# A change to a kernel

A Trainium2 kernel in raw Bass. Each change is traced through the code before it is run; then its result is given, and at the end why.

## The inputs

From the reference program:

~~~python
D_MODEL = 1024
BATCH = 1
SEQ = 1024
DEPTH = 1
DEC_BATCH = 1
DEC_SEQ = 64
PAST_LEN = 1024
CHUNK = 64
QUERY_BLOCK = 128
MIX_WIDTH = D_MODEL
RET_HEADS = 4
RET_HEAD_DIM = MIX_WIDTH // 2 // RET_HEADS
RET_WIDTH = RET_HEADS * RET_HEAD_DIM
RET_ROPE_THETA = 10000.0
ATT_HEADS = 8
ATT_HEAD_DIM = (MIX_WIDTH - RET_WIDTH) // ATT_HEADS
ATT_WIDTH = ATT_HEADS * ATT_HEAD_DIM
ATT_KV_HEADS = 2
ATT_ROT_DIM = ATT_HEAD_DIM // 4
ATT_ROPE_THETA = 500000.0
IDX_HEADS = 8
IDX_DIM = 64
IDX_ROT_DIM = IDX_DIM // 4
MAX_TOPK = 256
NORM_EPS = 1e-6
SPLIT_SIZES = (RET_WIDTH, RET_WIDTH, RET_WIDTH, RET_WIDTH,
               ATT_WIDTH, ATT_KV_HEADS * ATT_HEAD_DIM, ATT_KV_HEADS * ATT_HEAD_DIM, ATT_WIDTH,
               IDX_HEADS * IDX_DIM, IDX_DIM, IDX_HEADS)
D_IN = sum(SPLIT_SIZES)
SPLIT_POINTS = tuple(sum(SPLIT_SIZES[:i + 1]) for i in range(len(SPLIT_SIZES) - 1))
kernel_name = "hybrid_retention_dsa_stream_step"
_drawn_inputs = setup_inputs
def setup_inputs(seed: int = 0) -> dict:
    key = jax.random.key(seed)
    ks = jax.random.split(key, 11)
    f32 = jnp.float32
    return {
        'x_prompt': jax.random.normal(ks[0], (BATCH, SEQ, D_MODEL), f32),
        'x_sample': jax.random.normal(ks[1], (DEC_BATCH, DEC_SEQ, D_MODEL), f32),
        'state_ret': 0.05 * jax.random.normal(ks[2], (DEPTH, DEC_BATCH, RET_HEADS, RET_HEAD_DIM, RET_HEAD_DIM), f32),
        'cache_k': jax.random.normal(ks[3], (DEPTH, DEC_BATCH, PAST_LEN, ATT_KV_HEADS, ATT_HEAD_DIM), f32),
        'cache_v': jax.random.normal(ks[4], (DEPTH, DEC_BATCH, PAST_LEN, ATT_KV_HEADS, ATT_HEAD_DIM), f32),
        'cache_kidx': jax.random.normal(ks[5], (DEPTH, DEC_BATCH, PAST_LEN, IDX_DIM), f32),
        'norm_g': 1.0 + 0.05 * jax.random.normal(ks[6], (DEPTH, D_MODEL), f32),
        'w_in': jax.random.normal(ks[7], (DEPTH, D_MODEL, D_IN), f32) * (D_MODEL ** -0.5),
        'ret_gn_g': 1.0 + 0.05 * jax.random.normal(ks[8], (DEPTH, RET_WIDTH), f32),
        'w_out': jax.random.normal(ks[9], (DEPTH, MIX_WIDTH, D_MODEL), f32) * (MIX_WIDTH ** -0.5),
        'final_g': 1.0 + 0.05 * jax.random.normal(ks[10], (D_MODEL,), f32),
    }
def setup_inputs(seed=0):
    import zlib
    import numpy as np
    out = dict(_drawn_inputs(seed))
    spreads = {}
    factors = {'ret_gn_g': 3.006, 'cache_k': 2.672}
    for name, (base, spread) in spreads.items():
        noise = np.random.default_rng([zlib.crc32(name.encode()), seed]).standard_normal(out[name].shape)
        drawn = base * np.exp(spread * noise) if base else spread * noise
        out[name] = __import__('jax').numpy.asarray(drawn.astype(out[name].dtype))
    for name, factor in factors.items():
        out[name] = (out[name] * factor).astype(out[name].dtype)
    return out
~~~

## The kernel

This version passes the check below. Parts that the changes do not touch are left out, as marked.

~~~python
from contextlib import ExitStack
from math import erf, sqrt
import numpy as np
import concourse.bass as bass
from concourse import mybir
F32 = mybir.dt.float32
F32R = mybir.dt.float32r
BF16 = mybir.dt.bfloat16
ALU = mybir.AluOpType
ACT = mybir.ActivationFunctionType
AX_X = mybir.AxisListType.X
P = 128
D = 1024
KD = D // P
SEQ, DEC, PAST = 1024, 64, 1024
CHUNK = 64
NT = SEQ // P
TILES = NT + 1
SAMPLE = NT
RH, RD = 4, 128
AH, HD, KVH = 8, 64, 2
# ... lines 22 to 26 left out
BW = 512
# ... lines 28 to 45 left out
def groups_of(t):
# ... lines 47 to 53 stand in the diff
    order, last, exps = scores(0) + scores(1) + [("exp", 0, 0)], None, 1
# ... lines 55 to 79 left out
PRODUCTS = 3 * KD
def index_order(t):
    order, steps, done = [], [("index", h, c) for h in range(heads_of(t)) for c in range(len(chunks_of(t)))], 0
    spread = -(-len(steps) * 3 // 4)
    for i, step in enumerate(steps):
        order.append(step)
        if i < spread and t != SAMPLE:
# ... lines 87 to 93 stand in the diff
    if t == SAMPLE:
        order += [("fold", 0, c) for c in range(len(chunks_of(t)))]
# ... lines 96 to 103 stand in the diff
def normal_quantile(share):
# ... lines 105 to 125 left out
    first = (m < DEC) & (n < 2 * DEC)
# ... lines 127 to 151 left out
def hybrid_stream_step(nc, x_prompt, x_sample, state_ret, cache_k, cache_v, cache_kidx, norm_g, w_in,
# ... lines 153 to 155 left out
    xp, xs = x_prompt[0], x_sample[0]
# ... lines 157 to 165 left out
    ks_out, vs_out, is_out = (a[0, 0] for a in (k_s, v_s, kidx_s))
# ... lines 167 to 172 stand in the diff
            size = int(np.prod(shape[1:])) * (2 if dt == BF16 else 4)
            where = place if at is None else at
            t = nc.alloc_sbuf_tensor_at(name, shape, dt, offset=where[0])
            where[0] += (size + 31) // 32 * 32
            return t
        SLOTS = 4
# ... lines 179 to 182 left out
        at = [where_slots + (SLOTS - 1) * w_bytes]
        early = [sb(f"early{g}", [P, EARLY, BW], at=at) for g in range(2)]
        at = [where_slots + (2 * SLOTS - 1) * w_bytes]
        early += [sb(f"early{g}", [P, EARLY, BW], at=at) for g in range(2, 4)]
        STAGES = 3
# ... lines 188 to 200 left out
# ... lines 201 to 206 stand in the diff
        NK = PAST + DEC
        kT = sb("kT", [P, KVH, NK], F32R)
        kiT_hi, kiT_lo = (sb(f"kiT_{x}", [P, NK], F32R) for x in ("hi", "lo"))
# ... lines 210 to 233 left out
        at = [phase_start]
# ... lines 235 to 240 left out
        state_s = sb("state_s", [P, RH, RD], at=at)
# ... lines 242 to 247 left out
        mT_hi, mT_lo = (sb(f"mT_{x}", [P, KD, P], F32R, at=at) for x in ("hi", "lo"))
# ... lines 249 to 254 left out
        def sem(name):
            return ctx.enter_context(nc.semaphore(name))
        const_in = sem("const_in")
        x_in = sem("x_in")
# ... lines 259 to 266 left out
# ... lines 267 to 272 stand in the diff
# ... lines 273 to 306 left out
        turn = [0]
        def take(key, b=None):
            if b is None:
                b = turn[0] % (NB - 1)
                turn[0] += 1
            use[key] = (b, uses[b])
            uses[b] += 1
# ... lines 314 to 317 left out
        def take_attention(t):
# ... lines 319 to 326 stand in the diff
                    take((*step, t))
            take(("attended", t), NB - 1)
        def take_rows(t):
            for s in ("iq", "kv"):
                take((s, "A", t))
# ... lines 332 to 338 stand in the diff
# ... lines 339 to 353 left out
            for name, banks in (("turn_ci", 2 * (t == NT - 1)), ("turn_ck", 4 * (t == SAMPLE))):
                for b in range(banks):
# ... lines 356 to 374 stand in the diff
        def of(key):
            return bank[bank_use(key)[0]]
        def wait_filled(eng, key):
            b, n = bank_use(key)
            eng.wait_ge(filled[b], n + 1)
        def wait_drained(eng, key):
            b, n = bank_use(key)
            eng.wait_ge(drained[b], n + 1)
# ... lines 383 to 386 left out
        def fills(key):
# ... lines 388 to 416 stand in the diff
# ... lines 417 to 437 left out
        def turned_heads(t, key, r=slice(0, P)):
# ... lines 439 to 441 left out
        def packed(t, dst, half, r=slice(0, P)):
# ... lines 443 to 447 left out
# ... lines 448 to 471 stand in the diff
                 + [(None, "ci", 0), (None, "ck", 0), (None, "ck", 1)]
                 + slot_items(0, "rk") + slot_items(2, "rv") + slot_items(1, "rg")
                 + slot_items(3, "ag") + slot_items(0, "wo0") + slot_items(2, "wo1"))
        COLS = {"iq": [(C_IQ, 0, BW)], "kv": [(C_IK, 0, HD), (C_AK, HD, 2 * KVH * HD), (C_IW, HD + 2 * KVH * HD, IH)],
                "aq": [(C_AQ, 0, BW)], "rq": [(C_RQ, 0, BW)], "rk": [(C_RK, 0, BW)], "rv": [(C_RV, 0, BW)],
                "rg": [(C_RG, 0, BW)], "ag": [(C_AG, 0, BW)], "wo0": [(0, 0, BW)], "wo1": [(BW, 0, BW)]}
        item_no = {(w, k): i for i, (_, w, k) in enumerate(items)}
# ... lines 479 to 490 left out
        for slot, w, k in items:
# ... lines 492 to 497 left out
        SLOT = {w: slot for slot, w, _ in items}
        WIDTH = {w: sum(c[2] for c in COLS[w]) for w in COLS}
# ... lines 500 to 507 left out
        def _(sp):
            def load(i):
                slot, w, k = items[i]
                buf, (done, _) = raw(i), staged[i]
                if i >= N_EARLY + STAGES:
                    slot2, w2, k2 = items[i - STAGES]
                    if slot2 is None:
                        sp.wait_ge(doubled, DOUBLED[w2, k2])
                    else:
                        sp.wait_ge(w_split, split_no[w2, k2])
                if w == "ci":
                    sp.dma_start(buf[:].rearrange("p (b d) -> p b d", d=HD), ic).then_inc(done, 16)
                elif w == "ck":
                    sp.dma_start(buf[:].rearrange("p (b n) -> p b n", n=P), kc[:, 4 * k:4 * k + 4, :])\
                      .then_inc(done, 16)
                else:
                    rows = wo_rows if w.startswith("wo") else w_rows
                    for src, dst, n in COLS[w]:
                        sp.dma_start(buf[:, dst:dst + n], rows[:, k, src:src + n]).then_inc(done, 16)
            def load_early(w):
                for k in range(0, KD, EARLY):
                    i = item_no[w, k]
                    if i >= 4 * EARLY:
                        _, w2, k2 = items[i - 3 * EARLY - 1]
                        sp.wait_ge(w_split, split_no[w2, k2])
# ... lines 533 to 555 stand in the diff
            sp.dma_start(fold_t[:], fold).then_inc(const_in, 16)
# ... lines 557 to 625 stand in the diff
                    mm = pe.transpose(of(key)[:, j * P:(j + 1) * P], rows[:, j * P:(j + 1) * P], ident[:])
                mm.then_inc(*fills(key))
            def turn_heads(key, row, heads):
# ... lines 629 to 631 left out
                mm.then_inc(*fills(key))
# ... lines 633 to 644 left out
            def index(t):
# ... lines 646 to 651 left out
                for kind, h, c in index_order(t):
                    if kind == "aq":
# ... lines 654 to 660 stand in the diff
# ... lines 661 to 676 left out
            def between(name, t):
# ... lines 678 to 681 left out
                elif name == "turn":
# ... lines 683 to 690 stand in the diff
                if t == SAMPLE:
                    for b in range(4):
                        wait_drained(pe, ("turn_ck", b))
                for kind, h, n in attention_order(t):
# ... lines 695 to 715 left out
                    else:
# ... lines 717 to 727 left out
                        if last:
                            if h == heads_of(t) - 1:
                                mm.then_inc(*fills(("attended", t)))
                            else:
                                mm.then_inc(value_done, 1)
# ... lines 733 to 739 stand in the diff
# ... lines 740 to 752 left out
            def retain(t, st, ahead, first=False):
# ... lines 754 to 781 left out
                wait_drained(pe, ("scores", "R", t))
                key = ("out", "R", t)
                wait_free(pe, key)
                for h in range(RH):
                    out = of(key)[:, h * RD:(h + 1) * RD]
                    pe.matmul(out, rqdT[:, h, :], st[:, h, :], start=True, stop=False)
                    mm = pe.matmul(out, rsT[:, h, :], rv_row[:, h, :], start=False, stop=True)
# ... lines 789 to 822 stand in the diff
                    if t_last and half == 0:
                        turn_mixed(SAMPLE)
# ... lines 825 to 832 stand in the diff
                i = item_no[w, k]
# ... lines 834 to 841 left out
            def hi(key, dst, src=None):
                wait_filled(act, key)
                act.copy(dst, of(key)[:] if src is None else src).then_inc(hi_ready, 1)
# ... lines 845 to 847 left out
            def square_x(t):
                act.wait_ge(x_in, 32 * (t + 1))
# ... lines 850 to 853 left out
            def hi_queries(name, t, dst):
# ... lines 855 to 866 stand in the diff
# ... lines 867 to 922 left out
            for w in ("iq", "kv"):
# ... lines 924 to 930 stand in the diff
# ... lines 931 to 935 left out
            for t in range(TILES):
# ... lines 937 to 965 left out
                else:
# ... lines 967 to 973 stand in the diff
                        hi(("turn_ci", half), kiT_hi[:, half * BW:(half + 1) * BW])
# ... lines 975 to 996 left out
            def square(t):
# ... lines 998 to 1001 left out
                for h in range(RH):
                    ins = act.activation(ro[:, h, :], of(key)[:, h * RD:(h + 1) * RD], ACT.Square,
# ... lines 1004 to 1029 stand in the diff
            for k in range(4):
                round_w("wo0", k)
            def gates(t):
                for half, name in enumerate(("rg", "ag")):
                    key = (name, "O", t)
                    wait_filled(act, key)
                    if not (isinstance(t, int) and t == 0):
                        act.wait_ge(mixed_ready, 2 * t - 1 + half)
                    act.activation(gate[:, half * BW:(half + 1) * BW], of(key)[:], ACT.Silu)\
                       .then_inc(*drains(key))
            def hi_mixed(t):
                for half in range(2):
# ... lines 1042 to 1061 stand in the diff
        def _(dve):
# ... lines 1063 to 1071 left out
            def mean_square(rows, no):
                for half in range(2):
                    ins = dve.bn_stats(stats[:, half, :], rows[:, half * BW:(half + 1) * BW])
                ins.then_inc(stat_done, 1)
                parts = stats[:].rearrange("p a (b c) -> p (a b) c", c=3)
                dve.wait_ge(stat_done, STAT * no + 1)
                dve.tensor_tensor(mean2[:], parts[:, :, 1], parts[:, :, 1], ALU.mult).then_inc(stat_done, 1)
                dve.wait_ge(stat_done, STAT * no + 2)
                dve.scalar_tensor_tensor(out=mean2[:], in0=parts[:, :, 2], scalar=4.0 / D, in1=mean2[:],
                                         op0=ALU.mult, op1=ALU.add).then_inc(stat_done, 1)
                dve.wait_ge(stat_done, STAT * no + 3)
                dve.tensor_reduce(mean_sq[:, 0:1], mean2[:], AX_X, ALU.add).then_inc(stat_done, 1)
# ... lines 1084 to 1094 stand in the diff
                dve.tensor_tensor(dst, of(key)[:] if src is None else src, hi.bitcast(F32), ALU.subtract)\
                   .then_inc(*drains(key))
            def lo_below(t, key, half):
                r = slice(HD, P)
                lo(key, hi_no(*key), packed(t, iqT, half, r), packed(t, iqT, half, r), turned_heads(t, key, r))
# ... lines 1100 to 1109 stand in the diff
                steps[0] += 1
                ins.then_inc(topk_step, 1)
                dve.wait_ge(topk_step, steps[0])
            def add_index(t):
# ... lines 1114 to 1120 stand in the diff
                    key = ("index", h, c, t)
# ... lines 1122 to 1171 left out
            def choose(t):
# ... lines 1173 to 1179 left out
                with dve.If(off > 0):
# ... lines 1181 to 1183 left out
                    with dve.Fori(0, TOPK // 8):
# ... lines 1185 to 1187 left out
                        dve.match_replace(work[:, 0:n], top8[:], work[:, 0:n], TAKEN).then_inc(whole_step, 1)
# ... lines 1189 to 1197 stand in the diff
                    s = slice(t * P, t * P + (DEC if t == SAMPLE else P))
                    n = s.stop - s.start
                    dve.wait_ge(hi_ready, hi_no("turn_kv", "A", t))
# ... lines 1201 to 1207 left out
            def attend(t):
# ... lines 1209 to 1243 left out
                dve.tensor_tensor(ao[:, 0:heads * HD].rearrange("p (h d) -> p h d", d=HD),
                                  of(key)[:, 0:heads * HD].rearrange("p (h d) -> p h d", d=HD),
# ... lines 1246 to 1259 stand in the diff
            for t in range(TILES):
# ... lines 1261 to 1319 left out
            def retain(t, st, length):
                key = ("kv", "R", t)
                wait_filled(dve, key)
                wait_filled(dve, ("out", "R", t))
                for h in range(RH):
                    ins = dve.scalar_tensor_tensor(out=st[:, h, :], in0=st[:, h, :],
                                                   scalar=float(np.exp(LOG_GAMMA[h] * length)),
                                                   in1=of(key)[:, h * RD:(h + 1) * RD], op0=ALU.mult, op1=ALU.add)
                ins.then_inc(*drains(key))
                key = ("out", "R", t)
                dve.wait_ge(squared, t + 1)
                dve.tensor_scalar(group_sq[:], group_sq[:], 1.0 / RD, EPS, ALU.mult, ALU.add).then_inc(ms_ready, 1)
                dve.wait_ge(rstd_ready, power_no("retained", t) + 1)
                for h in range(RH):
                    ins = dve.scalar_tensor_tensor(out=ro[:, h, :], in0=of(key)[:, h * RD:(h + 1) * RD],
                                                   scalar=rstd[:, h:h + 1], in1=gn_t[:, h * RD:(h + 1) * RD],
                                                   op0=ALU.mult, op1=ALU.mult)
                ins.then_inc(*drains(key))
# ... lines 1338 to 1383 stand in the diff
                    s = slice(half_ * BW, (half_ + 1) * BW)
# ... lines 1385 to 1391 left out
            def output(t):
# ... lines 1393 to 1401 left out
                dve.wait_ge(rstd_ready, power_no("y", t) + 1)
                dve.scalar_tensor_tensor(out=y_row[:], in0=y_row[:], scalar=rstd[:, 0:1], in1=fg_t[:],
# ... lines 1404 to 1423 stand in the diff
# ... lines 1424 to 1429 left out
        def _(pool):
            def power(no, width):
                pool.wait_ge(ms_ready, no + 1)
                src = mean_sq[:, 1:2] if width == 1 else group_sq[:]
                pool.tensor_tensor(rstd[:, 0:width], src, cst[:, 8:9].broadcast_to([P, width]), ALU.pow)\
                    .then_inc(rstd_ready, 1)
# ... lines 1436 to 1506 left out
            def double(what, half, row, free):
                i = item_no[what, half]
                pool.wait_ge(*staged[i])
                wait_filled(pool, free)
                pool.tensor_copy(row[:], raw(i)[:].rearrange("p (b d) -> p b d", d=HD).unsqueeze(2)
                                 .broadcast_to([P, AH, 2, HD])).then_inc(doubled, 1)
# ... lines 1513 to 1527 left out
            for t in range(TILES):
# ... lines 1529 to 1535 left out
                if t + 1 < TILES:
                    rotate_iq(t + 1)
# ... lines 1538 to 1544 stand in the diff
                if t == NT - 1:
# ... lines 1546 to 1552 stand in the diff
            store_attended(SAMPLE)
            pool.wait_ge(ao_stored, AO_STORES)
            for dst, src in ((dec_t, decay), (dec_s, decay_sample), (start_t, from_start)):
                pool.dma_start(dst[:].rearrange("p h n -> p (h n)"), src).then_inc(r_const_in, 16)
            pool.dma_start(gn_t[:], gn_row.broadcast_to([P, BW]))\
                .then_inc(r_const_in, 16)
            pool.dma_start(state_s[:], state_ret[0, 0].rearrange("h d e -> d h e")).then_inc(r_const_in, 16)
# ... lines 1560 to 1574 left out
            def store_ro(t):
                wait_drained(pool, ("out", "R", t))
                pool.dma_start(ret_mem[bass.ds(t * P, P), :], ro[:].rearrange("p h d -> p (h d)"))\
# ... lines 1578 to 1590 stand in the diff
            retain_tile(0)
# ... lines 1592 to 1598 stand in the diff
            wait_drained(pool, ("kv", "R", NT - 1))
            pool.dma_start(ret_p[0, 0].rearrange("h d e -> d h e"), state[:]).then_inc(state_stored, 16)
            decay_queries(SAMPLE)
            def load_mix(t):
# ... lines 1603 to 1614 stand in the diff
                    pool.dma_start(y_sample[0], y_row[0:DEC, :]).then_inc(y_stored, 16)
                else:
# ... lines 1617 to 1623 stand in the diff
            pool.dma_start(ret_s[0, 0].rearrange("h d e -> d h e"), state_s[:]).then_inc(state_stored, 16)
            finish(0)
# ... lines 1626 to 1633 stand in the diff
_INS = ["x_prompt", "x_sample", "state_ret", "cache_k", "cache_v", "cache_kidx", "norm_g", "w_in", "ret_gn_g",
# ... lines 1635 to 1652 left out
~~~

## The check

Each version is built for the chip and then run in the instruction-level simulator with its race detector on. The run must end, and the outputs must be finite and agree with the reference within bounds. A version can fail by a data race, a semaphore race, a deadlock, NaN or inf, wrong values, a read of memory that it has not written, or a refusal by the build. The simulator fills memory that was never written with NaN and refuses most reads of bytes that still belong to an earlier tile.

## Change 1, to the kernel above

~~~diff
--- before.py
+++ after.py
@@ -47,7 +47,7 @@
     blocks = [(b, min(P, keys_of(t) - b * P)) for b in range(-(-keys_of(t) // P))]
     return [blocks[i:i + 4] for i in range(0, len(blocks), 4)]
 BETWEEN_HEADS = {1: "kv", 5: "turn"}
-LATE = {(NT - 1, 1): ("aq", SAMPLE), (NT - 1, 2): ("x", TILES)}
+LATE = {(NT - 1, 1): ("aq", SAMPLE)}
 def attention_order(t):
     scores = lambda h: [("score", h, c) for c in range(len(chunks_of(t)))]
     groups = range(len(groups_of(t)))
@@ -87,7 +87,7 @@
             upto = PRODUCTS * (i + 1) // spread
             order.append(("aq", done, upto))
             done = upto
-        if i == spread // 2:
+        if i == spread // 2 and t != SAMPLE:
             order.append(("scale", t + 1, 0))
         if i == spread and t != SAMPLE:
             order.append(("x", t + 1, 0))
@@ -96,8 +96,6 @@
     return order
 def index_steps(t):
     return [step[1:] for step in index_order(t) if step[0] == "index"]
-def x_of(t):
-    return ("A", t) if t < TILES else ("R", 0)
 SMALL = 28 + 2 * TILES
 def searched(t):
     return keys_of(t) > TOPK
@@ -167,6 +165,7 @@
     ks_out, vs_out = (a.rearrange("t h d -> t (h d)") for a in (ks_out, vs_out))
     att_mem = nc.dram_tensor("attended", (TILES * P, BW), F32).ap()
     ret_mem = nc.dram_tensor("retained", (TILES * P, BW), F32).ap()
+    xT_mem = nc.dram_tensor("turned_x", (TILES * P, 2, D), F32).ap()
     with ExitStack() as ctx:
         place = [(nc.sbuf_base + 63) // 32 * 32]
         def sb(name, shape, dt=F32, at=None):
@@ -201,6 +200,8 @@
         x_rstd = sb("x_rstd", [P, 1])
         xin = sb("xin", [P, D])
         x_heads = xin[:].rearrange("p (h a d) -> p h a d", a=2, d=HD)
+        at = [place[0]]
+        xT_raw = sb("xT_raw", [P, 2, KD, P], at=at)
         xT_hi = sb("xT_hi", [P, KD, P], F32R)
         xT_lo = sb("xT_lo", [P, KD, P], F32R)
         phase_start = place[0]
@@ -267,6 +268,9 @@
         ms_ready = sem("ms_ready")
         rstd_ready = sem("rstd_ready")
         xn_ready = sem("xn_ready")
+        xT_stored = sem("xT_stored")
+        xT_in = [sem(f"xT_in{half}") for half in range(2)]
+        xT_half_used = sem("xT_half_used")
         hi_ready = sem("hi_ready")
         rowed = sem("rowed")
         rope_step = sem("rope_step")
@@ -319,8 +323,6 @@
             for step in attention_order(t):
                 if step[:2] == ("between", "turn"):
                     take_turned(step[2])
-                elif step[:2] == ("between", "x"):
-                    take_x(step[2])
                 elif step[0] == "between" and step[1] != "weights":
                     take((step[1], "A", step[2]))
                 elif step[0] in ("score", "turn"):
@@ -332,7 +334,7 @@
             take_turned(t)
         def take_x(t):
             for half in range(2):
-                take((f"x{half}", *x_of(t)))
+                take((f"x{half}", "A", t))
         take_x(0)
         take_rows(0)
         for t in range(TILES):
@@ -356,19 +358,14 @@
                     take((name, b))
         take_attention(SAMPLE)
         base_r = list(uses)
-        for b in (3, 4):
-            base_r[b] -= 1
-        R_BANK = {"q": (0, 0), "k": (1, 0), "v": (2, 0), "x0": (3, 0), "x1": (4, 0), "turn_q": (5, 0),
-                  "turn_k": (6, 0), "kv": (6, 1), "scores": (7, 0), "out": (7, 1)}
-        R_USES = [1, 1, 1, 1, 1, 1, 2, 2]
-        base_o = [b + TILES * u for b, u in zip(base_r, R_USES)]
-        O_BANK = {"rg": 0, "ag": 1, "y1": 2, "x0": 3, "x1": 4, "turn0": 5, "turn1": 6, "y0": 7}
+        R_BANK = {"q": 0, "k": 1, "v": 2, "kv": 3, "out": 4, "turn_q": 5, "turn_k": 6, "scores": 7}
+        base_o = [b + TILES for b in base_r]
+        O_BANK = {"rg": 0, "ag": 1, "y1": 2, "turn0": 5, "turn1": 6, "y0": 7}
         def bank_use(key):
             if isinstance(key[-1], int) and key in use:
                 return use[key]
             if key[-2:-1] == ("R",):
-                b, k = R_BANK[key[0]]
-                return b, base_r[b] + key[-1] * R_USES[b] + k
+                return R_BANK[key[0]], base_r[R_BANK[key[0]]] + key[-1]
             if key[-2:-1] == ("O",):
                 return O_BANK[key[0]], base_o[O_BANK[key[0]]] + key[-1]
             raise KeyError(key)
@@ -388,29 +385,21 @@
             return filled[bank_use(key)[0]], 1
         def drains(key):
             return drained[bank_use(key)[0]], 1
-        R_HI, O_HI = 2, 4
         hi_a = ("turn_iq0", "turn_iq1", "turn_kv")
         hi_order = [(s, 0) for s in ("x0", "x1", *hi_a)]
         for t in range(TILES):
-            hi_order += [(s, t + 1) for s in ("x0", "x1") + hi_a * (t + 1 < TILES)]
+            hi_order += [(s, t + 1) for s in ("x0", "x1", *hi_a) if t + 1 < TILES]
             hi_order += [("turn_aq0", t), ("turn_aq1", t)]
             if t == NT - 1:
                 hi_order += [("ci0", t), ("ci1", t)]
             if t == SAMPLE:
                 hi_order += [(f"ck{b}", t) for b in range(4)]
-        hi_at = {(s, *x_of(t)): i + 1 for i, (s, t) in enumerate(hi_order)}
-        n = len(hi_order) - 2
-        hi_r = n
-        hi_o = hi_r + R_HI * TILES
+        hi_at = {(s, "A", t): i + 1 for i, (s, t) in enumerate(hi_order)}
+        hi_o = len(hi_order)
         def hi_no(s, phase, t):
             if isinstance(t, int) and (s, phase, t) in hi_at:
                 return hi_at[s, phase, t]
-            if phase == "R":
-                return hi_r + t * R_HI + {"x0": 1, "x1": 2}[s]
-            half = int(s[-1])
-            if s.startswith("x"):
-                return hi_o + half + (2 * t + 1 if isinstance(t, int) and t < 2 else O_HI * t - 1)
-            return hi_o + half + (O_HI * t + 3 if isinstance(t, int) and t == SAMPLE else O_HI * t + 5)
+            return hi_o + int(s[-1]) + 2 * t + 1
         index_no, group_no, value_no, n, v = {}, {}, {}, 0, 0
         for t in range(TILES):
             for h, c in index_steps(t):
@@ -448,24 +437,13 @@
         def aq_roped(t):
             return 2 * t + 2
         def stat_no(what, t):
-            if what == "y":
-                return 18 + t if isinstance(t, int) and t >= NT - 1 else 12 + 2 * t
-            if what == "O":
-                return 9 + t if isinstance(t, int) and t < 2 else 7 + 2 * t
-            return t
+            return 1 + t if what == "y" else t
         def power_no(what, t):
-            if what == "y":
-                return 27 + t if isinstance(t, int) and t >= NT - 1 else 21 + 2 * t
-            if what == "O":
-                return 16 + 2 * t
-            if what == "retained":
-                return 3 + 2 * t
-            if what == "R":
-                return t if isinstance(t, int) and t < 2 else 2 * t - 2
-            return t
+            return {"A": 0, "retained": 1, "y": 1 + TILES}[what] + t
+        def spill_no(phase, t):
+            return t + (TILES if phase == "O" else 0)
         R_CONSTS = 16 * 5
         AO_STORES = 16 * (NT + 4)
-        NORM = {"A": 0, "R": TILES, "O": 2 * TILES}
         def slot_items(slot, what):
             return [(slot, what, k) for k in range(KD)]
         items = (slot_items(0, "iq") + slot_items(1, "kv") + slot_items(2, "aq") + slot_items(3, "rq")
@@ -533,23 +511,38 @@
                     for src, dst, n in COLS[w]:
                         sp.dma_start(early[i // EARLY % 4][:, :, dst:dst + n], w_rows[:, k:k + EARLY, src:src + n])\
                           .then_inc(staged[i][0], 16)
-            def load_x(phase, t, wait=True):
-                if wait:
-                    prev = {"A": None, "R": ("x1", "A", SAMPLE), "O": ("x1", "R", SAMPLE)}[phase]
-                    if not (isinstance(t, int) and t == 0):
-                        prev = ("x1", phase, t - 1)
-                    if prev:
-                        wait_filled(sp, prev)
+            def load_x(t):
+                if t:
+                    wait_filled(sp, ("x1", "A", t - 1))
                 for half in range(2):
-                    src = xs if isinstance(t, int) and t == SAMPLE else xp[bass.ds(t * P + half * DEC, DEC), :]
+                    src = xs if t == SAMPLE else xp[t * P + half * DEC:t * P + (half + 1) * DEC, :]
                     sp.dma_start(xin[half * DEC:(half + 1) * DEC, :], src).then_inc(x_in, 16)
+            def store_turned(t):
+                wait_drained(sp, ("x1", "A", t))
+                sp.dma_start(xT_mem[t * P:(t + 1) * P, :, :], xT_raw[:].rearrange("p a k n -> p a (k n)"))\
+                  .then_inc(xT_stored, 16)
+            def load_turned(phase, t):
+                for half in range(2):
+                    if isinstance(t, int) and (phase, t) == ("R", 0):
+                        if half == 0:
+                            wait_filled(sp, ("aq", "A", SAMPLE))
+                            sp.wait_ge(xT_stored, 16 * TILES)
+                    elif half == 0:
+                        sp.wait_ge(xT_half_used, spill_no(phase, t))
+                    elif isinstance(t, int) and t == 0:
+                        wait_filled(sp, ("v", "R", SAMPLE))
+                    else:
+                        wait_filled(sp, ("v" if phase == "R" else "ag", phase, t - 1))
+                    s = slice(half * BW, (half + 1) * BW)
+                    sp.dma_start(xT_raw[:].rearrange("p a k n -> p a (k n)")[:, :, s],
+                                 xT_mem[bass.ds(t * P, P), :, s]).then_inc(xT_in[half], 16)
             def load_y(t):
                 if not (isinstance(t, int) and t == 0):
                     sp.wait_ge(y_stored, 16 * t)
                 for half in range(2):
                     src = xs if isinstance(t, int) and t == SAMPLE else xp[bass.ds(t * P + half * DEC, DEC), :]
                     sp.dma_start(y_row[half * DEC:(half + 1) * DEC, :], src).then_inc(y_in, 16)
-            load_x("A", 0)
+            load_x(0)
             sp.dma_start(cst[:], small).then_inc(const_in, 16)
             sp.dma_start(g_in[:], norm_g).then_inc(const_in, 16)
             sp.dma_start(ident[:], identity).then_inc(const_in, 16)
@@ -557,69 +550,76 @@
             sp.dma_start(rope_t[:], rope_att.rearrange("p (t n) -> p t n", n=2 * ROT)).then_inc(const_in, 16)
             load_early("iq")
             load_early("kv")
-            load_x("A", 1)
+            load_x(1)
             load_early("aq")
             for k in range(STAGES):
                 load(item_no["rq", k])
+            store_turned(0)
             for t in range(2, TILES):
-                load_x("A", t)
+                load_x(t)
                 for i in {4: (27, 28), 5: (29, 30), 6: (31,), 7: (32, 33, 34)}.get(t, ()):
                     load(i)
-            load_x("R", 0)
-            for i in range(item_no["rk", 0], item_no["rg", STAGES]):
+                store_turned(t - 1)
+            store_turned(SAMPLE)
+            for i in range(item_no["rk", 0], item_no["rk", STAGES]):
                 load(i)
-            wait_filled(sp, ("turn_ck", 3))
-            load_x("R", 1)
-            load_x("R", 2)
+            load_turned("R", 0)
+            for i in range(item_no["rk", STAGES], item_no["rg", STAGES]):
+                load(i)
+            load_turned("R", 1)
             for k in range(STAGES, KD):
                 load(item_no["rg", k])
-            with sp.Fori(3, NT) as t:
-                load_x("R", t)
-            load_x("R", SAMPLE)
-            load_x("O", 0)
+            with sp.Fori(2, TILES) as t:
+                load_turned("R", t)
+            load_turned("O", 0)
             for k in range(KD):
                 load(item_no["ag", k])
-            load_x("O", 1)
             load_y(0)
-            for k in range(KD):
+            for k in range(KD - 1):
                 load(item_no["wo0", k])
-            load_x("O", 2)
+            load_turned("O", 1)
+            load(item_no["wo0", KD - 1])
             for k in range(KD):
                 load(item_no["wo1", k])
-            with sp.Fori(3, NT) as t:
-                load_x("O", t)
+            load_turned("O", 2)
+            with sp.Fori(3, TILES) as t:
                 load_y(t - 2)
-            load_x("O", SAMPLE)
-            for t in (NT - 2, NT - 1, SAMPLE):
+                load_turned("O", t)
+            for t in (NT - 1, SAMPLE):
                 load_y(t)
         @block.tensor
         def _(pe):
-            def turn_x(phase, t):
-                pe.wait_ge(xn_ready, NORM[phase] + t + 1)
+            def turn_x(t):
+                pe.wait_ge(xn_ready, t + 1)
                 for half in range(2):
-                    key = (f"x{half}", phase, t)
+                    key = (f"x{half}", "A", t)
                     wait_free(pe, key)
                     for j in range(4):
                         k = 4 * half + j
                         mm = pe.transpose(of(key)[:, j * P:(j + 1) * P], xin[:, k * P:(k + 1) * P], ident[:])
                     mm.then_inc(*fills(key))
-            def product(key, slot, width, hi, lo, w=None, part=(0, PRODUCTS), x=None):
+            def product(key, slot, width, hi, lo, w=None, part=(0, PRODUCTS), x=None, last=False):
                 if part[0] == 0:
                     wait_free(pe, key)
                 out = of(key)[:, 0:width]
                 for i in range(*part):
                     k, which = i // 3, i % 3
                     if x and which == 0 and k % 4 == 0:
-                        wait_drained(pe, (f"{x[0]}{k // 4}", *x[1:]))
+                        if x[0] == "spill":
+                            pe.wait_ge(xT_in[k // 4], 16 * (x[1] + 1))
+                        else:
+                            wait_drained(pe, (f"{x[0]}{k // 4}", *x[1:]))
                     if w and which == 0:
                         pe.wait_ge(w_split, split_no[w, k])
                     mm = pe.matmul(out, (lo if which == 2 else hi)[:, k, :],
                                    (w_lo if which == 1 else w_hi)[slot][:, k, 0:width],
                                    start=(i == 0), stop=(i == PRODUCTS - 1))
+                    if last and i == PRODUCTS // 2 - 1:
+                        mm.then_inc(xT_half_used, 1)
                 if part[1] == PRODUCTS:
                     mm.then_inc(*fills(key))
-            def project(name, w, phase, t, first, part=(0, PRODUCTS), x=None):
-                product((name, phase, t), SLOT[w], WIDTH[w], xT_hi, xT_lo, w if first else None, part, x)
+            def project(name, w, phase, t, first, part=(0, PRODUCTS), x=None, last=False):
+                product((name, phase, t), SLOT[w], WIDTH[w], xT_hi, xT_lo, w if first else None, part, x, last)
             def turn_rows(key, rows, n):
                 wait_free(pe, key)
                 for j in range(n):
@@ -654,7 +654,7 @@
                         project("aq", "aq", "A", t, t == 0, (h, c))
                         continue
                     if kind == "x":
-                        turn_x(*x_of(t + 1))
+                        turn_x(t + 1)
                     if kind == "fold":
                         a, b = chunks_of(t)[c]
                         wait_drained(pe, ("index", heads_of(t) - 1, c, t))
@@ -683,8 +683,6 @@
                     turn_a(t)
                 elif name == "aq":
                     project("aq", "aq", "A", t, False)
-                elif name == "x":
-                    turn_x(*x_of(t))
             def attend(t):
                 for half in range(2):
                     wait_drained(pe, (f"turn_aq{half}", "A", t))
@@ -733,7 +731,7 @@
                         else:
                             mm.then_inc(value_done, 1)
             pe.wait_ge(const_in, 80)
-            turn_x("A", 0)
+            turn_x(0)
             for name in ("iq", "kv", "turn"):
                 between(name, 0)
             for t in range(TILES):
@@ -789,34 +787,30 @@
                 mm.then_inc(*fills(key))
                 ahead[2]()
             def project_r(name, t, first=False):
-                project(name, f"r{name}", "R", t, first, x=("x", "R", t) if name == "q" else None)
+                project(name, f"r{name}", "R", t, first, x=("spill", spill_no("R", t)) if name == "q" else None,
+                        last=(name == "v"))
             def retain_tile(t, first=False):
                 retain(t, state, (lambda: project_r("q", t + 1), lambda: project_r("k", t + 1),
                                   lambda: project_r("v", t + 1)), first)
             for name in "qkv":
                 project_r(name, 0, True)
-            turn_x("R", 1)
             retain_tile(0, True)
-            turn_x("R", 2)
-            with pe.Fori(1, NT - 1) as t:
+            with pe.Fori(1, NT) as t:
                 retain_tile(t)
-                turn_x("R", t + 2)
-            retain_tile(NT - 1)
-            turn_x("O", 0)
-            retain(SAMPLE, state_s, (lambda: project("rg", "rg", "O", 0, True, x=("x", "O", 0)), lambda: None,
-                                     lambda: project("ag", "ag", "O", 0, True)))
-            turn_x("O", 1)
+            def gate_r(t, first=False):
+                project("rg", "rg", "O", t, first, x=("spill", spill_no("O", t)))
+            def gate_a(t, first=False):
+                project("ag", "ag", "O", t, first, last=True)
+            retain(SAMPLE, state_s, (lambda: gate_r(0, True), lambda: None, lambda: gate_a(0, True)))
             def turn_mixed(t):
                 for half in range(2):
                     pe.wait_ge(mixed_ready, 2 * t + half + 1)
                     turn_rows((f"turn{half}", "O", t), mixed[:, half * BW:(half + 1) * BW], 4)
-            def out_tile(t, first=False, gates=True, x=True, t_last=False):
+            def out_tile(t, first=False, gates=True, t_last=False):
                 if gates:
-                    project("rg", "rg", "O", t + 1, False, x=("x", "O", t + 1))
+                    gate_r(t + 1)
                     turn_mixed(t)
-                    project("ag", "ag", "O", t + 1, False)
-                if x:
-                    turn_x("O", t + 2)
+                    gate_a(t + 1)
                 for half in range(2):
                     product((f"y{half}", "O", t), SLOT[f"wo{half}"], BW, mT_hi, mT_lo,
                             f"wo{half}" if first else None, x=("turn", "O", t) if half == 0 else None)
@@ -825,8 +819,8 @@
             out_tile(0, first=True)
             with pe.Fori(1, NT - 1) as t:
                 out_tile(t)
-            out_tile(NT - 1, x=False, t_last=True)
-            out_tile(SAMPLE, gates=False, x=False)
+            out_tile(NT - 1, t_last=True)
+            out_tile(SAMPLE, gates=False)
         @block.scalar
         def _(act):
             def round_w(w, k):
@@ -855,12 +849,14 @@
                 for half in range(2):
                     key = (f"{name}{half}", "A", t)
                     hi(key, packed(t, dst, half), turned_heads(t, key))
-            def hi_x(phase, t):
+            def hi_x(t):
+                if t:
+                    act.wait_ge(xT_stored, 16 * t)
                 for half in range(2):
-                    hi((f"x{half}", phase, t), xT_hi[:, 4 * half:4 * half + 4, :].rearrange("p k n -> p (k n)"))
+                    hi((f"x{half}", "A", t), xT_hi[:, 4 * half:4 * half + 4, :].rearrange("p k n -> p (k n)"))
             def between(name, t):
                 if name == "x":
-                    hi_x(*x_of(t))
+                    hi_x(t)
                 elif name == "aq":
                     key = ("aq", "A", t)
                     wait_filled(act, key)
@@ -924,7 +920,7 @@
                 for k in range(KD):
                     round_w(w, k)
                     if (w, k) == ("iq", 1):
-                        hi_x("A", 0)
+                        hi_x(0)
             between("iq", 0)
             square_x(1)
             between("kv", 0)
@@ -967,7 +963,7 @@
                     for name in ("iq", "kv", "turn"):
                         between(name, 1)
                 hi_queries("turn_aq", t, aqT_hi)
-                if t + 2 <= TILES:
+                if t + 2 < TILES:
                     square_x(t + 2)
                 if t == NT - 1:
                     for half in range(2):
@@ -1004,26 +1000,22 @@
                                          accum_out=group_sq[:, h:h + 1])
                 ins.then_inc(squared, 1)
             retained(0)
-            hi_x("R", 1)
             turned(0)
             for k in range(4):
                 round_w("rg", k)
             square(0)
             retained(1)
-            hi_x("R", 2)
             for k in range(4, KD):
                 round_w("rg", k)
             with act.Fori(1, NT - 1) as t:
                 turned(t)
                 square(t)
                 retained(t + 1)
-                hi_x("R", t + 2)
             turned(NT - 1)
             for k in range(4):
                 round_w("ag", k)
             square(NT - 1)
             retained(SAMPLE)
-            hi_x("O", 0)
             for k in range(4, KD):
                 round_w("ag", k)
             turned(SAMPLE)
@@ -1042,20 +1034,15 @@
                     hi((f"turn{half}", "O", t), mT_hi[:, 4 * half:4 * half + 4, :].rearrange("p k n -> p (k n)"))
             square(SAMPLE)
             gates(0)
-            hi_x("O", 1)
             for k in range(4, KD):
                 round_w("wo0", k)
             hi_mixed(0)
             for k in range(KD):
                 round_w("wo1", k)
             gates(1)
-            hi_x("O", 2)
-            with act.Fori(1, NT - 1) as t:
+            with act.Fori(1, NT) as t:
                 hi_mixed(t)
                 gates(t + 1)
-                hi_x("O", t + 2)
-            hi_mixed(NT - 1)
-            gates(SAMPLE)
             wait_filled(act, ("y1", "O", NT - 1))
             hi_mixed(SAMPLE)
         @block.vector
@@ -1084,11 +1071,10 @@
                 dve.wait_ge(stat_done, STAT * no + 4)
                 dve.tensor_scalar(mean_sq[:, 1:2], mean_sq[:, 0:1], 0.25, EPS, ALU.mult, ALU.add)\
                    .then_inc(ms_ready, 1)
-            def normalise(phase, t):
-                n = NORM[phase] + t
-                dve.wait_ge(x_in, 32 * (n + 1))
-                mean_square(xin, stat_no(phase, t))
-                dve.wait_ge(rstd_ready, power_no(phase, t) + 1)
+            def normalise(t):
+                dve.wait_ge(x_in, 32 * (t + 1))
+                mean_square(xin, stat_no("A", t))
+                dve.wait_ge(rstd_ready, power_no("A", t) + 1)
                 dve.tensor_scalar(xin[:], xin[:], rstd[:, 0:1], None, ALU.mult).then_inc(xn_ready, 1)
             def lo(key, hi_index, dst, hi, src=None):
                 dve.wait_ge(hi_ready, hi_index)
@@ -1100,10 +1086,10 @@
             def lo_key(g, s, src):
                 r = slice(HD * (1 - g), HD * (1 - g) + HD)
                 return dve.tensor_tensor(kT[r, g, s], src[r, :], kT[r, g, s].bitcast(F32), ALU.subtract)
-            def lo_x(phase, t):
+            def lo_x(t):
                 for half in range(2):
                     s = slice(4 * half, 4 * half + 4)
-                    lo((f"x{half}", phase, t), hi_no(f"x{half}", phase, t),
+                    lo((f"x{half}", "A", t), hi_no(f"x{half}", "A", t),
                        xT_lo[:, s, :].rearrange("p k n -> p (k n)"), xT_hi[:, s, :].rearrange("p k n -> p (k n)"))
             steps = [0]
             def step(ins):
@@ -1114,7 +1100,7 @@
                 dve.wait_ge(kv_roped, t + 1)
                 for kind, h, c in index_order(t):
                     if kind == "x":
-                        lo_x(*x_of(t + 1))
+                        lo_x(t + 1)
                     if kind != "index":
                         continue
                     a, b = chunks_of(t)[c]
@@ -1189,9 +1175,7 @@
                         dve.wait_ge(whole_step, 2)
                 step(dve.tensor_scalar(bias[:, 0:n], work[:, 0:n], BETWEEN, MASKED, ALU.is_gt, ALU.mult))
             def between(name, t):
-                if name == "x":
-                    lo_x(*x_of(t))
-                elif name == "turn":
+                if name == "turn":
                     for half in range(2):
                         lo_below(t, (f"turn_iq{half}", "A", t), half)
                     key = ("turn_kv", "A", t)
@@ -1246,14 +1230,14 @@
                                   rden[:, 0:heads].unsqueeze(2).broadcast_to([P, heads, HD]), ALU.mult)\
                    .then_inc(*drains(key))
             dve.memset(ones8[:], 1.0).then_inc(ones_ready, 1)
-            normalise("A", 0)
+            normalise(0)
             dve.wait_ge(const_in, 80)
             dve.wait_ge(ones_ready, 1)
             for w, n in (("iq", KD), ("kv", KD), ("aq", 4)):
                 for k in range(n):
                     split_w(w, k)
                     if (w, k) == ("iq", 1):
-                        lo_x("A", 0)
+                        lo_x(0)
             between("turn", 0)
             for k in range(4, KD):
                 split_w("aq", k)
@@ -1338,46 +1322,36 @@
             def retain_tile(t):
                 rotate_q(t + 1)
                 decay_scores(t, dec_t)
-                normalise("R", t + 2)
                 rotate_k(t + 1)
                 retain(t, state, P)
-                lo_x("R", t + 2)
-            normalise("R", 1)
             dve.wait_ge(ao_stored, AO_STORES)
             dve.memset(state[:], 0.0).then_inc(state_zero, 1)
             dve.wait_ge(state_zero, 1)
             rotate_q(0)
             rotate_k(0)
-            lo_x("R", 1)
             dve.wait_ge(r_const_in, R_CONSTS)
             rotate_q(1)
             decay_scores(0, dec_t)
-            normalise("R", 2)
             for k in range(4):
                 split_w("rg", k)
             rotate_k(1)
             retain(0, state, P)
-            lo_x("R", 2)
             for k in range(4, KD):
                 split_w("rg", k)
             with dve.Fori(1, NT - 1) as t:
                 retain_tile(t)
             rotate_q(SAMPLE)
             decay_scores(NT - 1, dec_t)
-            normalise("O", 0)
             rotate_k(SAMPLE)
             for k in range(4):
                 split_w("ag", k)
             retain(NT - 1, state, P)
-            lo_x("O", 0)
             for k in range(4, KD):
                 split_w("ag", k)
             decay_scores(SAMPLE, dec_s)
             for k in range(4):
                 split_w("wo0", k)
-            normalise("O", 1)
             retain(SAMPLE, state_s, DEC)
-            lo_x("O", 1)
             def mix(t):
                 dve.wait_ge(mix_in, 32 * (t + 1))
                 for half_, name in enumerate(("rg", "ag")):
@@ -1404,20 +1378,16 @@
                                          op0=ALU.mult, op1=ALU.mult).then_inc(y_ready, 1)
             def out_tile(t):
                 lo_mixed(t)
-                normalise("O", t + 2)
                 mix(t + 1)
-                lo_x("O", t + 2)
                 output(t)
             dve.wait_ge(fg_in, 16)
             mix(0)
             for k in range(4, KD):
                 split_w("wo0", k)
             lo_mixed(0)
-            normalise("O", 2)
             for k in range(KD):
                 split_w("wo1", k)
             mix(1)
-            lo_x("O", 2)
             output(0)
             with dve.Fori(1, NT - 1) as t:
                 out_tile(t)
@@ -1538,7 +1508,7 @@
                     rotate_kv(t + 1)
                 if t == SAMPLE:
                     rotate_aq(t)
-                    double("ck", 1, x_heads, ("x1", "R", 0))
+                    double("ck", 1, x_heads, ("x1", "A", SAMPLE))
                 if searched(t):
                     pool.wait_ge(far_ready, no + 1)
                     pool.partition_all_reduce(any_far, far, P, bass.bass_isa.ReduceOp.max).then_inc(any_ready, 1)
@@ -1546,7 +1516,7 @@
                     double("ci", 0, q_row, ("turn_iq1", "A", SAMPLE))
                 if t:
                     store_attended(t - 1)
-                if t + 2 <= TILES:
+                if t + 2 < TILES:
                     power_x(t + 2)
                 if t == SAMPLE:
                     pool.dma_start(v_sb[:, 0:NT, :], vc).then_inc(vcache_in, 16)
@@ -1578,13 +1548,11 @@
                     .then_inc(ro_stored, 16)
             def retain_tile(t):
                 decay_queries(t)
-                power(power_no("R", t + 2), 1)
                 decay_rows(t + 1, 0)
                 load_angles(t + 2)
                 power(power_no("retained", t), 4)
                 store_ro(t)
             load_angles(0)
-            power(power_no("R", 1), 1)
             pool.wait_ge(r_const_in, R_CONSTS)
             decay_rows(0, 0)
             load_angles(1)
@@ -1592,7 +1560,6 @@
             with pool.Fori(1, NT - 1) as t:
                 retain_tile(t)
             decay_queries(NT - 1)
-            power(power_no("O", 0), 1)
             decay_rows(SAMPLE, 4)
             power(power_no("retained", NT - 1), 4)
             store_ro(NT - 1)
@@ -1603,12 +1570,10 @@
                 rows = bass.ds(t * P, P)
                 pool.dma_start(mixed[:, 0:BW], ret_mem[rows, :]).then_inc(mix_in, 16)
                 pool.dma_start(mixed[:, BW:D], att_mem[rows, :]).then_inc(mix_in, 16)
-            def finish(t, x=True, more=True):
+            def finish(t, more=True):
                 if more:
                     wait_filled(pool, ("turn1", "O", t))
                     load_mix(t + 1)
-                if x:
-                    power(power_no("O", t + 2), 1)
                 power(power_no("y", t), 1)
                 pool.wait_ge(y_ready, t + 1)
                 if isinstance(t, int) and t == SAMPLE:
@@ -1617,7 +1582,6 @@
                     pool.dma_start(y_prompt[0, bass.ds(t * P, P), :], y_row[:]).then_inc(y_stored, 16)
             pool.wait_ge(ro_stored, 16 * NT)
             load_mix(0)
-            power(power_no("O", 1), 1)
             power(power_no("retained", SAMPLE), 4)
             store_ro(SAMPLE)
             wait_drained(pool, ("kv", "R", SAMPLE))
@@ -1626,8 +1590,8 @@
             with pool.Fori(1, NT - 1) as t:
                 finish(t)
             pool.wait_ge(ro_stored, 16 * TILES)
-            finish(NT - 1, x=False)
-            finish(SAMPLE, x=False, more=False)
+            finish(NT - 1)
+            finish(SAMPLE, more=False)
             pool.wait_ge(y_stored, 16 * TILES)
             pool.wait_ge(state_stored, 32)
             pool.wait_ge(kv_stored, 48 * TILES)
~~~

### Trace

1. Diff in order.
 - `LATE`, `index_order`, `x_of`, `take_x`: tile `TILES` (the old "R",0) leaves the attention phase, with its scale, x step and bank takes.
 - `xT_mem`: new DRAM tensor. `xT_raw`: new SBUF name placed at `[place[0]]`, just before `xT_hi` and `xT_lo`.
 - Four new semaphores: `xT_stored`, `xT_in[0..1]`, `xT_half_used`.
 - `R_BANK`, `base_r`, `base_o`, `O_BANK`: each R key gets its own bank.
 - `hi_order`, `hi_no`, `stat_no`, `power_no`, `spill_no`: new counts.
 - SP: `store_turned`, `load_turned`, new order of loads.
 - PE: `turn_x` only in phase A; `product` waits on the spill and increments mid-chain.
 - ACT, DVE, Pool: the R and O copies of hi_x, lo_x, normalise and power go; `double("ck", 1, …)` waits on another key.

2. Address of `xT_raw`. Its size per partition is 2·8·128·4 = 8192 bytes. `at` is a copy of the place, so `place[0]` does not move; `xT_hi` (4096) and `xT_lo` (4096) follow from the same offset. Plane a=0 is hi and a=1 is lo. No SBUF growth. Both DMA sides are F32, so there is no cast on the SP queue.

3. Stores in phase A. `store_turned(t)` does `wait_drained(sp, ("x1", "A", t))`, incremented by the DVE lo write, which itself waits on `hi_ready`. Both planes are therefore complete. Could tile t+1 overwrite them during the read? ACT runs `act.wait_ge(xT_stored, 16 * t)` before hi of t: for t=1 it needs 16, for t=8 it needs 128. DVE lo waits on that hi. Store t needs x1 of t drained, which follows the wait for store t-1, so only one store is ever in flight. Closed.

4. Can SP hold a store that ACT needs? Iteration t=4 runs load_x(4), load(27), load(28), store_turned(3); hi_x(4) needs store 3. Loads 27 and 28 wait for the splits of items 24 and 25 (rq 0 and 1). Where those splits stand is left out. In the old order the same loads preceded load_x(5), on which `square_x(t + 2)` at t=3 depends, so the rq splits had to precede that point. The printed names put some weight work in `attention_order` ("weights"); whether the rq splits stand ahead of index step 3 is unseen. The same question stands at t=7 (splits 29 to 31 before hi_x(7)). No printed line shows a cycle, though the exact position is unseen.

5. First reload. `load_turned("R", 0)` waits for `("aq", "A", SAMPLE)` filled and `xT_stored` at 16·9 = 144. For SAMPLE, index_order carries no aq step, so that projection is the late one, after iq and kv; it is the last phase A read of xT. All DRAM writes have landed. Closed.

6. Later reloads. Half 0 of (R,1) waits `xT_half_used` ≥ 1. The increment sits at i = 11 of v, i.e. k=3, which=2: the last read of k 0..3, as q and k come earlier on PE and matmuls complete in program order, as the Trainium skill's TensorE page states. Half 1 waits for v R 0 filled. (R,8) waits 8. (O,0) waits 9 and v R SAMPLE. (O,1) waits 10 and ag O 0; (O,8) waits 17. PE waits `16 * (x[1] + 1)`: 16 for (R,0), 144 for (R,8), 160 for (O,0), 288 for (O,8). Each half has its own semaphore, and the next load on it is issued only after PE passed the previous wait. The DMA page's warning about two DMAs sharing a count does not apply.

7. SP order against the weight stages.
 - R1 waits v R 0, which needs only rk/rv splits; rg 3 to 7 come after.
 - ACT and DVE reach rg 3 without R2.
 - (O,0) waits v SAMPLE, the end of retain(NT-1). That needs drains from retain(NT-2), decay_scores(NT-1), rotate_k(NT-1) and rows of NT-1, all before the ag rounds on ACT and DVE.
 - wo0 0..6 need splits up to wo0 3, made before mix(0); (O,1) then needs ag O 0 only; wo0 7 needs wo0 4, made after mix(0), which waits for gates(0) but not for (O,1).
 - wo1 follows lo_mixed(0), whose turn on PE needs (O,1), already issued.
 - In the Fori, load_y(1) needs y 0 stored, then (O,3), used in out_tile(2). No circle.

8. New R banks drop implied waits. Formerly turn_k(t+1) waited for kv t on bank 6, and scores(t+1) for out t on bank 7. Does `st` stay ordered? out(t+1) waits for bank 4, out t drained; DVE updates `st` and drains kv before that drain. First trip: the memset precedes decay_scores(0), whose drain PE awaits. `rsT`: decay_scores(t+1) needs scores t+1, issued after out t. `rqdT`: decay_queries(t+1) follows store_ro(t), which waits out t drained. `rv_row`: v of t+1 is issued after out. Turned rows for t+1 come from PE after out t. All hold.

9. Counts. R uses each bank once per tile, so `base_o = b + 9`; the removed `base_r[b] -= 1` matched the vanished pre-taken x R 0. Powers: A 0 is 0, retained 1..9, y 10..18; DVE raises ms_ready in that order and Pool serves it so. Stats: 0, then 1..9. `hi_o = len(hi_order)`, then two per O tile: hi_no of turn0 at t=0 is hi_o+1. ACT's `Fori(1, NT)` makes gates 2..8 and hi_mixed 1..7; SAMPLE follows. load_y runs 0, 1..6, 7, 8.

10. `xin` for ck: Pool waits x1 A SAMPLE filled, and nothing reloads xin later; the removed turn_ck wait guarded a load that is gone. `power_x`, `square_x` and scale all stop at tile 8 together, so xn_ready ends at 9.

11. F32R operands now come from a DMA of already rounded words under an F32 alias. Values are bit-identical. The Trainium skill does not say that this is refused.

12. Forecast: a pass. The riskiest access is the DMA refill of `xT_raw` under matmuls still reading xT; `sp.wait_ge(xT_half_used, spill_no(phase, t))` and the filled wait of v or ag close it. Residual doubt lies in the unseen rq split positions and the builder's view of the alias.

Verdict before the run: it passes the check (chance of passing: 80 in 100).

### Result

The version read memory that it had not written, or went out of bounds.

~~~text
RuntimeError: Attempt to read data for sbuf tensor xT_raw_78 (id: 35) accessed memory that's potentially conflicting with
  - xT_hi_79 (line 174, 
~~~

## Trying a fix

The message refuses a read through `xT_raw_78` (id 35) because its bytes may belong to `xT_hi_79`; 174 is the allocation line in `sb`, and the text is cut before any further name. The change places `xT_raw` at `at = [place[0]]` without moving `place[0]`, so `xT_hi` (4096 bytes) and `xT_lo` (4096 bytes) are separate tensors over its 8192 bytes. ACT and DVE write the planes by those names, then `store_turned` reads them as `xT_raw`. The order of events is sound; the second allocation is the fault. `load_turned` has the reverse slip: DMA writes `xT_raw` and PE reads the other names. One allocation must own all bytes, with both planes as views of it. That mends both directions, whereas changing only the store would leave the reload broken.

~~~diff
--- before.py
+++ after.py
@@ -201,8 +201,7 @@
         xin = sb("xin", [P, D])
         x_heads = xin[:].rearrange("p (h a d) -> p h a d", a=2, d=HD)
-        at = [place[0]]
-        xT_raw = sb("xT_raw", [P, 2, KD, P], at=at)
-        xT_hi = sb("xT_hi", [P, KD, P], F32R)
-        xT_lo = sb("xT_lo", [P, KD, P], F32R)
+        xT_raw = sb("xT_raw", [P, 2, KD, P], F32R)
+        xT_hi, xT_lo = xT_raw[:, 0, :, :], xT_raw[:, 1, :, :]
+        xT_words = xT_raw[:].bitcast(F32).rearrange("p a k n -> p a (k n)")
         phase_start = place[0]
         NK = PAST + DEC
@@ -520,5 +519,5 @@
             def store_turned(t):
                 wait_drained(sp, ("x1", "A", t))
-                sp.dma_start(xT_mem[t * P:(t + 1) * P, :, :], xT_raw[:].rearrange("p a k n -> p a (k n)"))\
+                sp.dma_start(xT_mem[t * P:(t + 1) * P, :, :], xT_words)\
                   .then_inc(xT_stored, 16)
             def load_turned(phase, t):
@@ -535,5 +534,5 @@
                         wait_filled(sp, ("v" if phase == "R" else "ag", phase, t - 1))
                     s = slice(half * BW, (half + 1) * BW)
-                    sp.dma_start(xT_raw[:].rearrange("p a k n -> p a (k n)")[:, :, s],
+                    sp.dma_start(xT_words[:, :, s],
                                  xT_mem[bass.ds(t * P, P), :, s]).then_inc(xT_in[half], 16)
             def load_y(t):
~~~

One allocation now owns both planes, so the store and the reload name the same tensor as the compute instructions. It takes 8192 bytes, as the two planes did, and no semaphore count moves. The `bitcast(F32)` keeps both DMA sides F32, so the SP queue has no cast. The new risk is a build rule that wants rounded writers for F32R matmul operands, now that the DMA writes their tensor as F32. Races behind the early stop remain possible. Chance of passing: 70 in 100.

The patched version passed the check.

The pass confirms that one allocation with two views satisfies the ownership check; the patched version was not run on a chip. Byte addresses, waits and transfers are those of the failing version, so the patch only quiets the check while the program does the same as before. It gives up no overlap and no part of the change. The views and both DMA operands were tested together, so the reload's refusal under separate names is unproven.

## Why change 1 failed

The deciding rule is in the check's statement: most reads of bytes that still belong to an earlier tile are refused. Order and equal addresses do not satisfy it. Before the change each plane was written and read under its own name, with no third name over them.

On a chip only the checker's objection is at issue: `wait_drained(sp, ("x1", "A", t))` orders the store after both writers, the offsets coincide, and the DMA page says a float32r source is read as float32. No chip run exists. The opposite direction, a load under `xT_raw` read by PE as `xT_hi`, would likely be refused too; not run.

The trace in hindsight. Step 11 went wrong. It met the "F32 alias", called the values "bit-identical" and treated the overlap as a matter of dtype, resting on the absence of a rule against it. Step 2 had already established that the bytes coincide, and step 3 argued the order, yet neither asked under which name the bytes were written. Listing the writers of `xT_raw` in the printed code gives only `load_turned`, and `load_turned("R", 0)` waits for all nine stores, so every store reads under a name that nothing has written.

Step 12's forecast of a pass fell with step 11: it named the refill under matmuls as the riskiest access, while the first store is met earlier. It left the alias as a doubt about the builder, although the check's text places that refusal in the simulator. The recounted numbers of steps 5 and 6 hold: 144 after nine stores, i = 11 as the last read of k 0 to 3, 288 for (O,8).

To carry over. When a change places a second SBUF tensor on bytes that other tensors use, check for each read that the bytes were last written under that same tensor; most reads of ordered, equal bytes under another name are refused by this simulator.
